# A change to a kernel

A Trainium2 kernel in raw Bass. Each change is traced through the code before it is run; then its result is given, and at the end why.

## The inputs

From the reference program:

~~~python
D_MODEL = 2048
BATCH = 1
SEQ = 256
DEPTH = 1
CONV_DIM = D_MODEL
CONV_WIDTH = 3
GDN_K_HEADS = 16
GDN_V_HEADS = 32
GDN_K_DIM = D_MODEL // GDN_K_HEADS
GDN_V_DIM = D_MODEL // GDN_V_HEADS
GDN_QK_WIDTH = GDN_K_HEADS * GDN_K_DIM
GDN_V_WIDTH = GDN_V_HEADS * GDN_V_DIM
GDN_CONV_WIDTH = 4
GDN_CHUNK = 64
FOX_HEADS = 16
FOX_DIM = D_MODEL // FOX_HEADS
FOX_WIDTH = FOX_HEADS * FOX_DIM
Q_BLOCK = 128
D_FF = 4 * D_MODEL
LN_EPS = 1e-5
NORM_EPS = 1e-6
DEEPNORM_ALPHA = (2 * DEPTH) ** 0.25
DEEPNORM_BETA = (8 * DEPTH) ** -0.25
SPLIT_SIZES = (CONV_DIM, CONV_DIM, CONV_DIM,
               GDN_QK_WIDTH, GDN_QK_WIDTH, GDN_V_WIDTH, GDN_V_WIDTH,
               GDN_V_HEADS, GDN_V_HEADS,
               FOX_WIDTH, FOX_WIDTH, FOX_WIDTH, FOX_HEADS,
               D_MODEL, D_MODEL, D_MODEL)
IN_WIDTH = sum(SPLIT_SIZES)
kernel_name = 'hybrid_conv_gdn_fox_gated_merge_deepnorm_adaln'
~~~

The reference program's inputs, by name, type and shape:

~~~text
x: float32 [1, 256, 2048]
c: float32 [1, 2048]
w_ada: float32 [1, 2048, 12288]
b_ada: float32 [1, 12288]
w_in: float32 [1, 2048, 26704]
conv_w: float32 [1, 3, 2048]
gdn_conv_w: float32 [1, 4, 6144]
gdn_a_log: float32 [1, 32]
gdn_dt_bias: float32 [1, 32]
gdn_norm_w: float32 [1, 64]
fox_f_bias: float32 [1, 16]
w_branch_a: float32 [1, 2048, 2048]
w_branch_b: float32 [1, 2048, 2048]
w_branch_c: float32 [1, 2048, 2048]
w_o: float32 [1, 2048, 2048]
ln1_g: float32 [1, 2048]
ln1_b: float32 [1, 2048]
w_ff1: float32 [1, 2048, 8192]
w_ff2: float32 [1, 8192, 2048]
ln2_g: float32 [1, 2048]
ln2_b: float32 [1, 2048]
~~~

## The kernel

This version passes the check below. Parts that the changes do not touch are left out, as marked.

~~~python
import concourse.bass as bass
from concourse import mybir
from contextlib import ExitStack
import math
F32 = mybir.dt.float32
F32R = mybir.dt.float32r
ALU = mybir.AluOpType
ACT = mybir.ActivationFunctionType
P = 128
S = 256
MT = S // P
D = 2048
KT = D // P
NC = 512
NCH = D // NC
BPC = NC // P
UK = 2
UPJ = KT // UK
RAWS = 4
PARTS = 4
FENCES = 4
LEAD = 3
DFF = 4 * D
VH = 32
DV = D // VH
CH = 64
NCK = S // CH
FH = 16
KPC = BPC
VPC = NC // DV
PAIRS = KPC // 2
LEVELS = 5
TAPS_A, TAPS_G = 3, 4
LN_EPS, NORM_EPS = 1e-5, 1e-6
LOG_TERMS = 8
ALPHA = 2.0 ** 0.25
BIG = 1e30
NMOD = 6 * NCH
NMOD_FIRST = 2 * NCH
OFF_CB, OFF_CC, OFF_CH = 0, D, 2 * D
OFF_GQ, OFF_GK, OFF_GV, OFF_GZ = 3 * D, 4 * D, 5 * D, 6 * D
OFF_BA = 7 * D
OFF_FQ = 7 * D + 2 * VH
OFF_FK, OFF_FV, OFF_F = OFF_FQ + D, OFF_FQ + 2 * D, OFF_FQ + 3 * D
OFF_MA = OFF_F + FH
NSM = 2 * VH + FH
MAIN_JOBS = (OFF_GQ, OFF_GK, OFF_GV, OFF_GZ, OFF_FQ, OFF_FK, OFF_FV, OFF_CC, OFF_CH, OFF_CB)
J_GQ, J_GK, J_GV, J_GZ, J_FQ, J_FK, J_FV, J_CC, J_CH, J_CB = range(10)
MAIN_UNITS = len(MAIN_JOBS) * UPJ
MODS = (NMOD - NMOD_FIRST) // NCH
MAIN_RAW = MAIN_UNITS + MODS * UPJ
MOD_AFTER = (*range(3, 11), 15, 16, 24, 25, *range(35, 43), *range(49, 61))
R_MAIN = NMOD_FIRST * UPJ
R_MERGE = R_MAIN + NCH * MAIN_RAW
R_OUT = R_MERGE + 3 * NCH * 2 * UPJ
R_FF = R_OUT + NCH * UPJ
J_MERGE = NCH * len(MAIN_JOBS)
J_OUT = J_MERGE + 3 * NCH * 2
J_FF = J_OUT + NCH
FFQ = DFF // D
FF_JOBS = 2 * NCH
MOD_BANK = (0, 0, 3, 3)
def mod_after(u):
    return MOD_AFTER.index(u) if u in MOD_AFTER else None
def raw_place(u):
    return u + sum(mod_after(v) is not None for v in range(min(u, MAIN_UNITS)))
def plain_place(u):
    return u
class Signal:
    def __init__(self, sem, per):
        self.sem, self.per, self.made = sem, per, 0
    def value(self, i, k):
        return i * self.per + k
class Order:
    def __init__(self, eng, sem):
        self.eng, self.sem, self.base, self.i, self.pad, self.n, self.last = eng, sem, 0, 0, 0, 0, None
    def begin(self, i, pad):
        self.i, self.pad, self.n, self.last = i, pad, 0, None
    def do(self, ins, sig=None, k=None):
        if sig is None:
            self.n += 1
            ins.then_inc(self.sem, 1)
            self.last = (self.sem, self.i * self.pad + (self.base + self.n))
        else:
            sig.made += 1
            ins.then_inc(sig.sem, 1)
            self.last = (sig.sem, sig.value(self.i, k))
    def do_count(self, ins, sem, value):
        ins.then_inc(sem, 1)
        self.last = (sem, value)
    def after(self):
        if self.last is not None:
            self.eng.wait_ge(self.last[0], self.last[1])
            self.last = None
    def end(self, passes=1):
        assert self.n <= self.pad, (self.n, self.pad)
        self.after()
        if self.n:
            self.eng.wait_ge(self.sem, self.i * self.pad + (self.base + self.n))
        if self.pad > self.n:
            self.eng.sem_inc(self.sem, self.pad - self.n)
        self.base += passes * self.pad
        self.i = 0
def layer_program(nc, x, c, w_ada, b_ada, w_in, conv_w, gdn_conv_w, gdn_a_log, gdn_dt_bias,
# ... lines 105 to 107 left out
    with ctx:
        base = (nc.sbuf_base + 31) // 32 * 32
        top = [0]
        def sb(name, shape, dt=F32, at=None):
            size = (4 * math.prod(shape[1:]) + 31) // 32 * 32
            if at is None:
                at = top[0]
                top[0] += size
            assert base + at + size <= nc.sbuf_usable_end, (name, at, size, nc.sbuf_usable_end)
            return nc.alloc_sbuf_tensor_at(name, shape, dt, offset=base + at)
        def flat(t):
            return t[:, :, :].rearrange("p a b -> p (a b)")
# ... lines 120 to 125 left out
        QC = sb("QC", [P, BPC, S])
        KC = sb("KC", [P, BPC, S])
        VC = sb("VC", [P, BPC, S])
        FV = VC[:, :, :].rearrange("p (m b) s -> p m (b s)", m=MT)
        SZ = sb("SZ", [P, MT, NC])
        ktok = sb("ktok", [P, MT, NC])
        vtok = sb("vtok", [P, MT, NC])
        FQ = sb("FQ", [P, BPC, S])
        FK = sb("FK", [P, BPC, S])
        at0 = top[0]
        X = [dict() for _ in range(2)]
        for e in range(2):
# ... lines 138 to 145 left out
            X[e]["O1"] = X[e]["V"][:, 0, :]
        y_at = top[0]
        yT = [sb(f"y_{b}_T", [P, KT, S]) for b in "abc"]
        ident = sb("ident", [P, P])
        ones = sb("ones", [P, P])
        upper = sb("upper", [P, P])
        chunk_upper = sb("chunk_upper", [P, P])
        level_mask = sb("level_mask", [P, LEVELS + 1, P])
        causal_big = sb("causal_big", [P, P])
        mod = sb("mod", [P, 6 * KT])
        bada = sb("bada", [P, 6 * KT])
        c_act = sb("c_act", [P, KT])
        lnc_at = top[0]
        top[0] += 4 * 2 * KT
        cwg = sb("cwg", [P, TAPS_G, 3 * KT])
        cwa = sb("cwa", [P, TAPS_A, KT])
# ... lines 162 to 165 left out
        cur = sb("cur", [P, 5, MT, VPC])
        cur_cd = sb("cur_cd", [P, NCK, VPC])
        cur_f = sb("cur_f", [P, MT, KPC])
        cur_cwg = sb("cur_cwg", [P, 3, TAPS_G, BPC])
        cur_cwa = sb("cur_cwa", [P, TAPS_A, BPC])
        eps_b = sb("eps_b", [P, 3])
        fmax = sb("fmax", [P, 2, MT * KPC])
        rms = sb("rms", [P, MT * VPC])
        macc = sb("macc", [P, 2, NC])
        stage = sb("stage", [P, MT, NC])
        chunk_ones = sb("chunk_ones", [P, P], at=top[0] - 4 * MT * NC)
        half_rows = sb("half_rows", [P, 2, P], at=top[0] - 4 * MT * NC + 4 * P)
        SC = sb("SC", [P, KPC, 3 * P], at=at0)
        BI = sb("BI", [P, KPC, 3 * P], at=at0 + 4 * KPC * 3 * P)
        PT = sb("PT", [P, KPC, 3 * P], at=at0 + 8 * KPC * 3 * P)
        osq = [X[1]["T"], X[1]["TT"]]
        norm_tmp = [flat(X[e][n]) for n in ("B", "T") for e in range(2)]
        x_sb = sb("x_sb", [P, MT, D], at=y_at)
        uT = sb("uT", [P, KT, S], at=y_at + 16384)
# ... lines 185 to 188 left out
        lnc = sb("lnc", [P, 2, KT], at=lnc_at)
        log_s = sb("log_s", [P, MT, NSM], at=tmp_at)
        log_s2 = sb("log_s2", [P, MT, NSM], at=tmp_at + 4 * MT * NSM)
        gpar = sb("gpar", [P, 2 * VH + FH], at=y_at + 41984)
        z_hi = sb("z_hi", [P, KT, S], F32R, at=tmp_at)
        z_lo = sb("z_lo", [P, KT, S], F32R, at=tmp_at + 16384)
        merged = sb("merged", [P, MT, D], at=tmp_at + 32768)
        sig = sb("sig", [P, MT, NC], at=tmp_at + 49152)
        gated = sb("gated", [P, MT, NC], at=tmp_at + 53248)
        x1 = sb("x1", [P, MT, D], at=y_at)
        xr = sb("xr", [P, MT, D], at=y_at + 16384)
        gate_b = sb("gate_b", [P, D], at=y_at + 32768)
        ln_g = sb("ln_g", [P, D], at=y_at + 40960)
        ln_b = sb("ln_b", [P, D], at=tmp_at + 49152)
        gate2_b = sb("gate2_b", [P, D], at=tmp_at + 32768)
        ff_part = sb("ff_part", [P, MT, NC], at=tmp_at + 32768 + 8192)
        stats = sb("stats", [P, MT, NCH, 6], at=tmp_at + 57344)
        aggr = sb("aggr", [P, MT, 2], at=tmp_at + 57344 + 256)
        rstd = sb("rstd", [P, MT], at=tmp_at + 57344 + 288)
        acc = [ctx.enter_context(nc.psum_tensor(f"acc{p}", [P, MT, NC], F32)) for p in range(2)]
        bank = [ctx.enter_context(nc.psum_tensor(f"bank{p}", [P, NC], F32)) for p in range(4)]
        def signal(name, per=1):
            return Signal(ctx.enter_context(nc.semaphore(name)), per)
        raw_ready = [signal(f"raw_ready{s}") for s in range(RAWS)]
        raw_free, hi_ready, lo_ready, units_used = (
            signal(n) for n in ("raw_free", "hi_ready", "lo_ready", "units_used"))
        acc_free = [signal(f"acc_free{p}") for p in range(2)]
        own = {n: ctx.enter_context(nc.semaphore(f"{n}_order")) for n in ("act", "dve", "pool")}
        met = {n: signal(f"{n}_met") for n in ("pe", "act", "dve", "pool")}
        c_in, x_in, p_in, g_in, ws_in, ln_in, stored, slots_granted = (
            signal(n) for n in ("c_in", "x_in", "p_in", "g_in", "ws_in", "ln_in", "stored", "slots_granted"))
        N = {}
        for name, per in dict(
                ident_made=1, masks_made=1, c_turned_in=1, c_made=1, x_turned=1, x_copied=1, rows_turned=1, rows_in=1,
                macc_first=1, mcol_first=1, mod_first=1, u_even=1, u_odd=1,
                u_hi_made=1, u_lo_made=1, small_done=1, small_in=1, small_neg=1, small_exp=1, small_sp=1, logs_made=1,
                sums_done=1, sums_in=1, decay_left=1, ln_var=1, ln_rstd=1, out_made=1,
                macc_ready=MODS, mcol_done=MODS, mod_made=MODS,
                turned=3, cur_made=1, tap_made=3, conv_made=3, silu_made=3, sq_made=1, ssq_done=1, rn_made=1, qk_made=1,
                tok_done=2, k_tok_in=1, v_tok_in=1,
                kk_done=4, gb_done=4, d_made=4, decay_made=4, low_made=4, it_made=4, it_masked=4,
                low_turned=4, l_made=4, b_made=4 * (LEVELS + 1), t1_made=4, t1_turned=4, tt1_made=4,
                v_done=4 * LEVELS, v_made=4 * LEVELS, d_done=4 * LEVELS,
                tt_made=4 * LEVELS, t_made=4 * (LEVELS - 1), kb_made=4, vb_made=4,
                wt_done=4, wt_made=4, u_done=4, uu_made=4,
                ws_done=4 * NCK, qs_done=4 * NCK, vs_made=4 * NCK, o1_made=4 * NCK,
                in_done=4 * NCK, su_done=4 * NCK, s_made=4 * NCK, s_zero=4, o_made=4 * NCK,
                osq_made=MT, rms_in=1, rms_out=1, rms_used=1, yb_tok=MT, yb_turned=1, yb_made=1,
                f_turned=2, f_made=2, cum_done=1, bias_made=1, scores_done=1, fmax_made=1,
                scored=1, fexp_made=1, finv_made=1, prob_made=1, prob_turned=1, probT_made=1, yc_done=1, yc_made=1,
                c_turned=3, cc_made=1, ch_made=1, conv3_made=1, ya_made=1,
                y_hi=1, y_lo=1, z_turned=1, z_hi_made=1, z_lo_made=1, gate_done=1, gate_made=1,
                merged_made=1, ln_scaled=1, xhat_made=1, xhat_turned=1, u2_even=1, u2_odd=1, u2_hi=1, u2_lo=1,
                base_made=1, squared=NCH, h_turned=NCH, h_hi=NCH, h_lo=UPJ).items():
            N[name] = signal(name, per)
        fences = {n: signal(f"{n}_fence", FENCES) for n in ("pe", "act", "dve", "pool")}
        block = ctx.enter_context(nc.Block())
        w_in_t = w_in[0].rearrange("(k p) n -> p k n", p=P)
        w_ada_t = w_ada[0].rearrange("(k p) n -> p k n", p=P)
        w_br_t = [w[0].rearrange("(k p) n -> p k n", p=P) for w in (w_branch_a, w_branch_b, w_branch_c)]
        w_o_t = w_o[0].rearrange("(k p) n -> p k n", p=P)
        w_ff1_t = w_ff1[0].rearrange("(k p) n -> p k n", p=P)
        w_ff2_t = w_ff2[0].rearrange("(k p) n -> p k n", p=P)
        def meet(eng, me, n, order=None):
            if order is not None:
                order.after()
            eng.sem_inc(met[me].sem, 1)
            for other in met:
                if other != me:
                    eng.wait_ge(met[other].sem, n)
        def fence(eng, me, i, n, order=None, meanwhile=None):
            if order is not None:
                order.after()
            eng.sem_inc(fences[me].sem, 1)
            if meanwhile is not None:
                meanwhile()
            for other in fences:
                if other != me:
                    eng.wait_ge(fences[other].sem, fences[other].value(i, n))
        def halves_of(t, l, which):
            return t[:, :, :].rearrange("p q (b h c) -> p q b h c", h=2, c=2 << l)[:, :, :, which, :]
        def d_halves(e, which, l):
            packed = bank[2 + e][:, which * 4 * CH:(which + 1) * 4 * CH]
            return packed.rearrange("p (q b c) -> p q b c", q=4, c=2 << l)
        def d_half(e, which, q, l):
            return d_halves(e, which, l)[:, q]
        def u2(g, which):
            t = stage[:, g % 2, :]
            return t.rearrange("p (a b) -> p a b", a=2) if which == 2 else t[:, which * S:(which + 1) * S]
        def job_wait(eng, j):
            eng.wait_ge(units_used.sem, j * UPJ + (PARTS + UPJ))
        @block.sync
        def _(sp):
            def load(r, rl, src, k0, col):
                if not isinstance(col, int):
                    col = sp.snap(col)
                if not isinstance(k0, int):
                    k0 = sp.snap(k0)
                sp.wait_ge(raw_free.sem, r + 1)
                sp.sem_inc(slots_granted.sem, 1)
                sp.dma_start(raw[:, rl % RAWS, :, :], src[:, bass.ds(k0, UK), bass.ds(col, NC)]
                             ).then_inc(raw_ready[rl % RAWS].sem, 16)
# ... lines 291 to 321 left out
            for m in range(MT):
                sp.wait_ge(N["out_made"].sem, m + 1)
                sp.dma_start(out[0, m * P:(m + 1) * P, :], x1[:, m, :]).then_inc(stored.sem, 16)
            sp.wait_ge(stored.sem, 16 * MT)
        @block.gpsimd
        def _(pool):
# ... lines 328 to 342 left out
            def keep(t, pattern, start, cm, fill=0.0, op=ALU.is_ge):
                o.do(g.affine_select(out=t, in_=t, compare_op=op, fill=fill, base=start, pattern=pattern,
                                     channel_multiplier=cm))
                o.after()
# ... lines 347 to 366 left out
                def wait(name, k):
                    pool.wait_ge(N[name].sem, N[name].value(i, k))
# ... lines 369 to 374 left out
                        def scale_by(n, width):
                            return cur[:, n, :, 2 * k:2 * k + 2].unsqueeze(3).broadcast_to([P, MT, 2, width])
# ... lines 377 to 435 left out
        def _(act):
            o = Order(act, own["act"])
            a = nc.scalar
            def activate(dst, src, func, name=None, k=None, **kw):
                o.do(a.activation(dst, src, func, **kw), N[name] if name else None, k)
            def hi_unit(n, u, r, rl):
                act.wait_ge(raw_ready[rl % RAWS].sem, r)
                act.wait_ge(units_used.sem, n + 1)
                a.activation(w_hi[:, u % PARTS, :, :], raw[:, rl % RAWS, :, :], ACT.Copy).then_inc(hi_ready.sem, 1)
            def slots(i, units, unit0, raws, raw0, place, count):
                def one():
                    s = count[0]
                    count[0] += 1
                    if s % 2 and s // 2 < units:
                        u = s // 2 + LEAD
                        rl = place(u)
                        hi_unit(i * units + (unit0 + u), u, i * (16 * raws // RAWS) + 16 * ((raw0 + rl) // RAWS + 1), rl)
                def go_on(times=1):
                    for _ in range(times):
                        one()
                return go_on
            act.dma_start(rows[0:KT, 4, :], c[0].rearrange("(r p) -> r p", p=P)).then_inc(c_in.sem, 16)
            act.dma_start(x_sb[:, :, :], x[0].rearrange("(m p) n -> p m n", p=P)).then_inc(x_in.sem, 16)
            act.dma_start(rows[0:6 * KT, 0, :], b_ada[0].rearrange("(r p) -> r p", p=P)).then_inc(p_in.sem, 16)
            for n, src in enumerate((ln1_g, ln1_b)):
                act.dma_start(rows[KT * (n + 1):KT * (n + 2), 4, :], src[0].rearrange("(r p) -> r p", p=P)).then_inc(p_in.sem, 16)
            taps_rows = gdn_conv_w[0].rearrange("w (r p) -> (w r) p", p=P)
            for h in range(2):
                act.dma_start(rows[0:96, 1 + h, :], taps_rows[96 * h:96 * h + 96, :]).then_inc(p_in.sem, 16)
            act.dma_start(rows[0:TAPS_A * KT, 3, :], conv_w[0].rearrange("w (r p) -> (w r) p", p=P)).then_inc(p_in.sem, 16)
            for at, n, src in ((0, VH, gdn_a_log), (VH, VH, gdn_dt_bias), (2 * VH, FH, fox_f_bias)):
                act.dma_start(gpar[:, at:at + n], src[0].partition_broadcast(P)).then_inc(g_in.sem, 16)
            act.dma_start(norm_w[:, :], gdn_norm_w[0].partition_broadcast(P)).then_inc(g_in.sem, 16)
            act.dma_start(ws[:, :, 0:2 * VH], w_in_t[:, :, OFF_BA:OFF_BA + 2 * VH]).then_inc(ws_in.sem, 16)
            act.dma_start(ws[:, :, 2 * VH:NSM], w_in_t[:, :, OFF_F:OFF_F + FH]).then_inc(ws_in.sem, 16)
            o.begin(0, 60)
            act.wait_ge(N["c_turned_in"].sem, 1)
# ... lines 473 to 484 left out
            def make_hi(g):
                act.wait_ge(N["u_odd"].sem, g + 1)
                act.wait_ge(N["u_even"].sem, g + 1)
                activate(u_hi[:, 2 * g:2 * g + 2, :], uT[:, 2 * g:2 * g + 2, :], ACT.Copy, "u_hi_made", g + 1)
# ... lines 489 to 495 left out
            for u in range(LEAD):
                hi_unit(u, u, 16 * ((R_MAIN + u) // RAWS + 1), u)
            act.wait_ge(g_in.sem, 16 * 4)
            activate(gpar[:, 0:VH], gpar[:, 0:VH], ACT.Exp)
            act.wait_ge(N["small_done"].sem, 1)
# ... lines 501 to 515 left out
            with act.Fori(0, NCH) as i:
# ... lines 517 to 519 left out
                def wait(name, k):
                    act.wait_ge(N[name].sem, N[name].value(i, k))
                def until(job):
                    while count[0] < (job + 1) * KT:
                        next_slot()
                def take_job(job, dst, func=ACT.Copy):
                    until(job)
                    job_wait(act, i * len(MAIN_JOBS) + job)
                    o.do_count(a.activation(dst, acc[job % 2][:, :, :], func),
                               acc_free[job % 2].sem, i * (len(MAIN_JOBS) // 2) + (job // 2 + 2))
# ... lines 530 to 650 left out
                for h in range(2):
                    activate(yT[1][:, bass.ds(i * BPC + 2 * h, 2), :],
                             bank[h][:, :].rearrange("p (a b) -> p a b", a=2), ACT.Copy,
                             *(("yb_made", 1) if h else ()))
                wait("finv_made", 1)
                for f in range(KPC):
                    for t in range(MT):
                        s_ = SC[:, f, t * P:(1 + 2 * t) * P]
                        activate(s_, s_, ACT.Copy, *(("prob_made", 1) if (f, t) == (KPC - 1, MT - 1) else ()),
                                 scale=fmax[:, 1, MT * f + t:MT * f + t + 1])
                next_slot(2)
                next_slot()
                wait("prob_turned", 1)
                for f in range(KPC):
                    activate(PT[:, f, :], bank[f][:, 0:3 * P], ACT.Copy, *(("probT_made", 1) if f == KPC - 1 else ()))
                next_slot(4)
                for n, job in ((1, J_CH), (2, J_CB)):
                    wait("c_turned", n)
                    if n == 1:
                        for h in range(2):
                            activate(FQ[:, 2 * h:2 * h + 2, :].rearrange("p a b -> p (a b)"), bank[h][:, :], ACT.Copy,
                                     *(("cc_made", 1) if h else ()))
                    take_job(job, stage[:, :, :])
                    next_slot(2)
                assert count[0] >= 2 * MAIN_UNITS
                o.end(NCH)
            meet(act, "act", 1, o)
            def hi_split(dst, src, name, first):
                for n in range(4):
                    activate(dst[:, 4 * n:4 * n + 4, :], src[:, 4 * n:4 * n + 4, :], ACT.Copy, name, first + n)
            for b in range(3):
                o.begin(0, 10)
                if b:
                    job_wait(act, J_MERGE + 2 * NCH * b - 1)
                hi_split(z_hi, yT[b], "y_hi", 4 * b + 1)
                o.end()
                with act.Fori(0, NCH) as i:
                    o.begin(i, 10)
                    count = [0]
                    next_slot = slots(i, 2 * UPJ, J_MERGE * UPJ + b * 2 * UPJ * NCH, 2 * UPJ,
                                      R_MERGE + b * 2 * UPJ * NCH, plain_place, count)
                    for _ in range(KT + 1):
# ... lines 693 to 695 left out
                    act.wait_ge(acc_free[1].sem, i + (j // 2 + 1))
                    o.do_count(a.activation(sig[:, :, :], acc[0][:, :, :], ACT.Sigmoid),
                               acc_free[0].sem, i + (j // 2 + 2))
                    while count[0] < 4 * UPJ:
                        next_slot()
                    o.end(NCH)
            act.wait_ge(N["y_lo"].sem, 3 * 4)
            act.dma_start(x1[:, :, :], x[0].rearrange("(m p) n -> p m n", p=P)).then_inc(ln_in.sem, 16)
            act.dma_start(ln_g[:, :], ln1_g[0].partition_broadcast(P)).then_inc(ln_in.sem, 16)
            o.begin(0, 40)
            for n in range(8):
                act.wait_ge(N["z_turned"].sem, n + 1)
                activate(z_hi[:, 2 * n:2 * n + 2, :], bank[n % 4][:, :].rearrange("p (a b) -> p a b", a=2), ACT.Copy, "z_hi_made", n + 1)
            act.wait_ge(N["merged_made"].sem, 3 * NCH)
            act.dma_start(ln_b[:, :], ln1_b[0].partition_broadcast(P)).then_inc(ln_in.sem, 16)
            def gate_rows(which, dst):
                for n in range(NCH):
                    act.wait_ge(N["gate_done"].sem, which * NCH + n + 1)
                    activate(dst[:, n * NC:(n + 1) * NC], bank[n][:, :], ACT.Copy, "gate_made", which * NCH + n + 1)
            gate_rows(0, gate_b)
            o.end()
            with act.Fori(0, NCH // 2) as i:
                count = [0]
                next_slot = slots(i, 2 * UPJ, J_OUT * UPJ, 2 * UPJ, R_OUT, plain_place, count)
                while count[0] < 4 * UPJ:
                    next_slot()
            def ln_scale(which):
                act.wait_ge(N["ln_var"].sem, (which + 1) * MT)
                activate(rstd[:, :], aggr[:, :, 1], ACT.Ln, bias=eps_b[:, 2:3])
                o.after()
                activate(rstd[:, :], rstd[:, :], ACT.Exp, "ln_rstd", which + 1, scale=-0.5)
            o.begin(0, 60)
            gate_rows(1, gate2_b)
            ln_scale(0)
            def make_hi(g):
                act.wait_ge(N["u2_even"].sem, g + 1)
                act.wait_ge(N["u2_odd"].sem, g + 1)
                activate(u_hi[:, 2 * g:2 * g + 2, :], u2(g, 2), ACT.Copy, "u2_hi", g + 1)
            for g in range(KT // 2):
                k = 2 * g
                act.wait_ge(N["xhat_turned"].sem, k + 1)
                if g >= 2:
# ... lines 738 to 745 left out
            with act.Fori(0, FFQ) as i:
# ... lines 747 to 749 left out
                for j in range(NCH):
# ... lines 751 to 761 left out
                    for h in range(2):
                        activate(z_hi[:, 4 * j + 2 * h:4 * j + 2 * h + 2, :],
                                 bank[2 * (j % 2) + h][:, :].rearrange("p (a b) -> p a b", a=2), ACT.Copy,
                                 *(("h_hi", j + 1) if h else ()))
                while count[0] < FF_JOBS * KT:
                    next_slot()
                o.end(FFQ)
            act.wait_ge(N["base_made"].sem, 1)
            act.dma_start(ln_g[:, :], ln2_g[0].partition_broadcast(P)).then_inc(ln_in.sem, 16)
            act.dma_start(ln_b[:, :], ln2_b[0].partition_broadcast(P)).then_inc(ln_in.sem, 16)
            o.begin(0, 20)
            ln_scale(1)
            o.end()
        @block.vector
        def _(dve):
            o = Order(dve, own["dve"])
            v = nc.vector
            def tt(dst, in0, in1, op, name=None, k=None):
                o.do(v.tensor_tensor(dst, in0, in1, op), N[name] if name else None, k)
            def ts(dst, in0, s1, s2, op0, op1=ALU.bypass, name=None, k=None):
                o.do(v.tensor_scalar(dst, in0, s1, s2, op0, op1), N[name] if name else None, k)
            def stt(dst, in0, scalar, in1, op0, op1, name=None, k=None):
                o.do(v.scalar_tensor_tensor(dst, in0, scalar, in1, op0, op1), N[name] if name else None, k)
            def copy(dst, src, name=None, k=None):
                o.do(v.tensor_copy(dst, src), N[name] if name else None, k)
            def lo_unit(n, u, rl):
                dve.wait_ge(hi_ready.sem, n + 1)
                dve.wait_ge(units_used.sem, n + 1)
                v.tensor_tensor(w_lo[:, u % PARTS, :, :], raw[:, rl % RAWS, :, :], w_hi[:, u % PARTS, :, :],
                                ALU.subtract).then_inc(lo_ready.sem, 1)
                dve.wait_ge(lo_ready.sem, n + 1)
                dve.sem_inc(raw_free.sem, 1)
            def mod_unit(m, r, rl, into):
                dve.wait_ge(raw_ready[rl % RAWS].sem, r)
                for q in range(UK):
                    k = UK * m + q
                    src = raw[:, rl % RAWS, q, :]
                    o.after()
                    if k == 0:
                        ts(into, src, c_act[:, 0:1], None, ALU.mult)
                    else:
                        stt(into, src, c_act[:, k:k + 1], into, ALU.mult, ALU.add)
                o.after()
                dve.sem_inc(raw_free.sem, 1)
            def slots(i, units, unit0, raws, raw0, place, count):
                def one():
                    s = count[0]
                    count[0] += 1
                    if s % 2 and s // 2 < units:
                        u = s // 2 + LEAD
                        rl = place(u)
                        lo_unit(i * units + (unit0 + u), u, rl)
                        m = mod_after(u) if place is raw_place and u < MAIN_UNITS else None
                        if m is not None:
                            n = m // UPJ
                            if m % UPJ == 0 and n >= 2:
                                dve.wait_ge(N["mcol_done"].sem, N["mcol_done"].value(i, n - 1))
                            rl += 1
                            mod_unit(m % UPJ, i * (16 * raws // RAWS) + 16 * ((raw0 + rl) // RAWS + 1), rl, macc[:, n % 2, :])
                            if m % UPJ == UPJ - 1:
                                dve.sem_inc(N["macc_ready"].sem, 1)
                def go_on(times=1):
                    for _ in range(times):
                        one()
                return go_on
# ... lines 827 to 845 left out
            def make_lo(g):
                dve.wait_ge(N["u_hi_made"].sem, g + 1)
                tt(u_lo[:, 2 * g:2 * g + 2, :], uT[:, 2 * g:2 * g + 2, :], u_hi[:, 2 * g:2 * g + 2, :], ALU.subtract, "u_lo_made", g + 1)
# ... lines 849 to 857 left out
            dve.wait_ge(N["small_in"].sem, 1)
            dve.wait_ge(g_in.sem, 16 * 4)
            def both(t):
                return t.unsqueeze(1).broadcast_to([P, MT, t.shape[1]])
# ... lines 862 to 897 left out
            with dve.Fori(0, NCH) as i:
# ... lines 899 to 901 left out
                def wait(name, k):
                    dve.wait_ge(N[name].sem, N[name].value(i, k))
                def until(job):
                    while count[0] < (job + 1) * KT:
                        next_slot()
                def taps(dst, srcs, w, ntap, sig_name, sig_k, between=0, first=0):
                    for n in range(first, ntap):
                        o.after()
                        for b in range(BPC):
                            tap = ntap - 1 - n
                            last = n == ntap - 1 and b == BPC - 1
                            args = (sig_name, sig_k) if last else (None, None)
                            if n == 0:
                                ts(dst[:, b, :], srcs(b), w(b, tap), None, ALU.mult, name=args[0], k=args[1])
                            else:
                                stt(dst[:, b, n:S], srcs(b)[:, 0:S - n], w(b, tap), dst[:, b, n:S], ALU.mult, ALU.add, *args)
                        next_slot(between)
                def mod_columns(n):
                    wait("mcol_done", n + 1)
                    at = i * (MODS * BPC) + (NMOD_FIRST + n) * BPC
                    tt(mod[:, bass.ds(at, BPC)], bank[MOD_BANK[n]][:, 0:BPC], bada[:, bass.ds(at, BPC)], ALU.add, "mod_made", n + 1)
                def halves(n):
                    return lambda b: bank[n + b // 2][:, (b % 2) * S:(b % 2 + 1) * S]
# ... lines 925 to 962 left out
                        def over_heads(lo):
                            a = bank[e][:, lo:lo + MT * P].rearrange("p (t c) -> p t c", t=MT)
                            return a.unsqueeze(2).broadcast_to([P, MT, 2, P])
# ... lines 966 to 1091 left out
                for h in range(2):
                    tt(yT[0][:, bass.ds(i * BPC + 2 * h, 2), :].rearrange("p a b -> p (a b)"),
                       FK[:, 2 * h:2 * h + 2, :].rearrange("p a b -> p (a b)"), bank[h][:, :], ALU.mult, *(("ya_made", 1) if h else ()))
                next_slot()
                assert count[0] >= 2 * MAIN_UNITS
                o.end(NCH)
            o.begin(0, 8)
            scale2 = mod[:, 4 * KT:5 * KT]
            ts(scale2, scale2, 1.0, None, ALU.add)
            o.after()
            tt(lnc[:, :, :], lnc[:, :, :], scale2.unsqueeze(1).broadcast_to([P, 2, KT]), ALU.mult)
            o.after()
            tt(lnc[:, 1, :], lnc[:, 1, :], mod[:, 3 * KT:4 * KT], ALU.add)
            o.end()
            meet(dve, "dve", 1, o)
            for b in range(3):
                for n in range(4):
                    dve.wait_ge(N["y_hi"].sem, 4 * b + n + 1)
                    tt(z_lo[:, 4 * n:4 * n + 4, :], yT[b][:, 4 * n:4 * n + 4, :], z_hi[:, 4 * n:4 * n + 4, :], ALU.subtract, "y_lo", 4 * b + n + 1)
                with dve.Fori(0, NCH) as i:
                    o.begin(i, 4)
# ... lines 1113 to 1130 left out
            for n in range(8):
                dve.wait_ge(N["z_hi_made"].sem, n + 1)
                tt(z_lo[:, 2 * n:2 * n + 2, :].rearrange("p a b -> p (a b)"), bank[n % 4][:, :],
                   z_hi[:, 2 * n:2 * n + 2, :].rearrange("p a b -> p (a b)"), ALU.subtract, "z_lo_made", n + 1)
            dve.wait_ge(ln_in.sem, 16 * 3)
            o.begin(0, 4)
            ts(ln_g[:, :], ln_g[:, :], ALPHA, None, ALU.mult)
            ts(ln_b[:, :], ln_b[:, :], ALPHA, None, ALU.mult, name="ln_scaled", k=1)
            o.end()
            dve.wait_ge(N["gate_made"].sem, NCH)
            with dve.Fori(0, NCH // 2) as i:
                o.begin(i, 8)
                count = [0]
                next_slot = slots(i, 2 * UPJ, J_OUT * UPJ, 2 * UPJ, R_OUT, plain_place, count)
                for j in range(2):
                    while count[0] < (j + 1) * KT:
                        next_slot()
                    job_wait(dve, i * 2 + (J_OUT + j))
                    cols = bass.ds(i * (2 * NC) + j * NC, NC)
                    gb = gate_b[:, cols].unsqueeze(1).broadcast_to([P, MT, NC])
                    o.do_count(v.tensor_tensor(xr[:, :, cols], acc[j][:, :, :], gb, ALU.mult), acc_free[j].sem, i + (J_OUT // 2 + 2))
                    o.after()
# ... lines 1153 to 1158 left out
            o.begin(0, 60)
            def ln_statistics(which):
                for m in range(MT):
                    o.do(v.bn_aggr(aggr[:, m, :], stats[:, m, :, :].rearrange("p a b -> p (a b)")), N["ln_var"], which * MT + m + 1)
                dve.wait_ge(N["ln_rstd"].sem, which + 1)
            ln_statistics(0)
            for n in range(NCH):
# ... lines 1166 to 1168 left out
            def make_lo(g):
                dve.wait_ge(N["u2_hi"].sem, g + 1)
                tt(u_lo[:, 2 * g:2 * g + 2, :], u2(g, 2), u_hi[:, 2 * g:2 * g + 2, :], ALU.subtract, "u2_lo", g + 1)
# ... lines 1172 to 1211 left out
            ln_statistics(1)
            dve.wait_ge(ln_in.sem, 16 * 5)
            for m in range(MT):
                stt(xr[:, m, :], xr[:, m, :], aggr[:, m, 0:1], ln_g[:, :], ALU.subtract, ALU.mult)
# ... lines 1216 to 1219 left out
        def _(pe):
            t_ = nc.tensor
            def mm(dst, lhsT, rhs, start=True, stop=True):
                return t_.matmul(dst, lhsT, rhs, start=start, stop=stop)
            def turn(dst, src):
                return t_.transpose(dst, src, ident[:, :])
            def k_tile(n, u, q, dst, j, left):
# ... lines 1227 to 1240 left out
            def slots(i, units, unit0, count, left):
                def one():
                    s = count[0]
                    count[0] += 1
                    if s < 2 * units:
                        job = s // KT
                        k_tile(i * units + (unit0 + s // 2), s // 2, s % 2, job % 2,
                               i * (units // UPJ // 2) + (unit0 // UPJ + job) // 2 + 1, left(job, s))
                def go_on(times=1):
                    for _ in range(times):
                        one()
                return go_on
# ... lines 1253 to 1255 left out
            pe.sem_inc(N["mcol_first"].sem, 2)
            pe.wait_ge(c_in.sem, 16)
            pe.wait_ge(N["ident_made"].sem, 1)
            t_.transpose(bank[1][:, 0:KT], rows[0:KT, 4, :], ident[0:KT, 0:KT]).then_inc(N["c_turned_in"].sem, 1)
            pe.wait_ge(x_in.sem, 16)
            for n in range(8):
                if n >= 2:
# ... lines 1263 to 1267 left out
                last.then_inc(N["x_turned"].sem, 1)
            pe.wait_ge(p_in.sem, 16 * 6)
            for n, (at, r) in enumerate(((0, 96), (96, 96), (192, 96), (288, 48), (336, 3 * KT))):
                last = t_.transpose(bank[0][:, at:at + r], rows[0:r, n, :], ident[0:r, 0:r])
# ... lines 1272 to 1274 left out
            for n in range(NMOD_FIRST):
# ... lines 1276 to 1279 left out
                last.then_inc(N["mcol_first"].sem, 1)
            pe.wait_ge(ws_in.sem, 32)
            pe.wait_ge(N["x_copied"].sem, 8)
            for k in range(KT):
# ... lines 1284 to 1297 left out
            with pe.Fori(0, NCH) as i:
                count = [0]
                next_slot = slots(i, MAIN_UNITS, 0, count, lambda job, s: (u_hi, u_lo))
                def wait(name, k):
                    pe.wait_ge(N[name].sem, N[name].value(i, k))
                def until(job):
                    while count[0] < (job + 1) * KT:
                        next_slot()
                def wait_taken(job):
                    pe.wait_ge(acc_free[job % 2].sem, i * (len(MAIN_JOBS) // 2) + (job // 2 + 2))
                def turn_stage(b0, name, k):
                    for b in range(BPC):
                        for m in range(MT):
                            last = turn(bank[b0 + b // 2][:, (b % 2) * S + m * P:(b % 2) * S + (m + 1) * P],
                                        stage[:, m, b * P:(b + 1) * P])
                    last.then_inc(N[name].sem, 1)
                def mod_columns(n):
                    wait("macc_ready", n + 1)
                    for b in range(BPC):
                        last = mm(bank[MOD_BANK[n]][:, b:b + 1], macc[:, n % 2, b * P:(b + 1) * P], ones[:, 0:1])
                    last.then_inc(N["mcol_done"].sem, 1)
# ... lines 1319 to 1491 left out
                for f in range(KPC):
                    for n in range(3):
                        last = turn(bank[f][:, n * P:(n + 1) * P], SC[:, f, n * P:(n + 1) * P])
                last.then_inc(N["prob_turned"].sem, 1)
                next_slot(2)
# ... lines 1497 to 1520 left out
            for b in range(3):
                with pe.Fori(0, NCH) as i:
                    count = [0]
                    def merge_left(job, s):
                        if job == 0:
                            return u_hi, u_lo
                        if s % 4 == 0:
                            pe.wait_ge(N["y_lo"].sem, 4 * b + (s - KT) // 4 + 1)
                        return z_hi, z_lo
                    next_slot = slots(i, 2 * UPJ, J_MERGE * UPJ + b * 2 * UPJ * NCH, count, merge_left)
                    for _ in range(4 * UPJ):
                        next_slot()
            for n in range(8):
                pe.wait_ge(N["merged_made"].sem, 2 * NCH + n // 2 + 1)
                if n >= 4:
                    pe.wait_ge(N["z_lo_made"].sem, n - 3)
                for q in range(2):
                    k = 2 * n + q
                    for m in range(MT):
                        last = turn(bank[n % 4][:, q * S + m * P:q * S + (m + 1) * P], merged[:, m, k * P:(k + 1) * P])
                last.then_inc(N["z_turned"].sem, 1)
            def gate_rows(which, at):
                for n in range(NCH):
                    if which:
                        pe.wait_ge(N["gate_made"].sem, NCH)
                    for b in range(BPC):
                        k = at + n * BPC + b
                        last = mm(bank[n][:, b * P:(b + 1) * P], mod[:, k:k + 1].broadcast_to([P, P]), ident[:, :])
                    last.then_inc(N["gate_done"].sem, 1)
            pe.wait_ge(N["z_lo_made"].sem, 8)
            gate_rows(0, 2 * KT)
            with pe.Fori(0, NCH // 2) as i:
                count = [0]
                next_slot = slots(i, 2 * UPJ, J_OUT * UPJ, count, lambda job, s: (z_hi, z_lo))
                for _ in range(4 * UPJ):
                    next_slot()
            gate_rows(1, 5 * KT)
            pe.wait_ge(N["gate_made"].sem, 2 * NCH)
            for k in range(KT):
                pe.wait_ge(N["xhat_made"].sem, k // BPC + 1)
                if k >= 4:
                    pe.wait_ge(N["u2_odd" if k % 2 else "u2_even"].sem, k // 2 - 1)
                for m in range(MT):
                    last = turn(bank[k % 4][:, m * P:(m + 1) * P], x1[:, m, k * P:(k + 1) * P])
                last.then_inc(N["xhat_turned"].sem, 1)
            with pe.Fori(0, FFQ) as i:
                count = [0]
                def ff_left(job, s):
                    if job == 0 and s % 2 == 0:
                        pe.wait_ge(N["u2_lo"].sem, s // 2 + 1)
                    if job < NCH:
                        return u_hi, u_lo
                    if job == NCH and s % 2 == 0:
                        pe.wait_ge(N["h_lo"].sem, N["h_lo"].value(i, (s - NCH * KT) // 2 + 1))
                    return z_hi, z_lo
                next_slot = slots(i, FF_JOBS * UPJ, J_FF * UPJ, count, ff_left)
                for j in range(FF_JOBS):
                    while count[0] < (j + 1) * KT:
                        next_slot()
                    if j < NCH:
                        next_slot(2)
                        pe.wait_ge(N["squared"].sem, N["squared"].value(i, j + 1))
                        for b in range(BPC):
                            for m in range(MT):
                                last = turn(bank[2 * (j % 2) + b // 2][:, (b % 2) * S + m * P:(b % 2) * S + (m + 1) * P],
                                            stage[:, m, b * P:(b + 1) * P])
                        last.then_inc(N["h_turned"].sem, 1)
_INPUTS = ["x", "c", "w_ada", "b_ada", "w_in", "conv_w", "gdn_conv_w", "gdn_a_log", "gdn_dt_bias",
           "gdn_norm_w", "fox_f_bias", "w_branch_a", "w_branch_b", "w_branch_c", "w_o", "ln1_g", "ln1_b",
           "w_ff1", "w_ff2", "ln2_g", "ln2_b"]
def kernel(**inputs):
    import numpy as np
    import concourse.bacc as bacc
    from concourse.bass_utils import run_bass_kernel_spmd
    nc = bacc.Bacc("TRN2", target_bir_lowering=False, num_devices=1)
    arrays, args = {}, []
    for name in _INPUTS:
        arrays[f"in_{name}"] = np.ascontiguousarray(inputs[name])
        args.append(nc.dram_tensor(f"in_{name}", arrays[f"in_{name}"].shape, F32, kind="ExternalInput").ap())
    out = nc.dram_tensor("out_dram", (1, S, D), F32, kind="ExternalOutput").ap()
    layer_program(nc, *args, out)
    return run_bass_kernel_spmd(nc, [arrays], core_ids=[0]).results[0]["out_dram"]
~~~

## The check

Each version is built for the chip and then run in the instruction-level simulator with its race detector on. The run must end, and the outputs must be finite and agree with the reference within bounds. A version can fail by a data race, a semaphore race, a deadlock, NaN or inf, wrong values, a read of memory that it has not written, or a refusal by the build. The simulator fills memory that was never written with NaN and refuses most reads of bytes that still belong to an earlier tile. The race detector takes semaphore waits and drains, with what follows from them, as order. Queue order serves between TensorE's matmuls and transposes, except in the row-tile case below; on another engine it does not order a compute instruction's write after an earlier compute instruction's read, whatever the distance. It also counts as data races, when nothing orders them, two engines on one PSUM bank and 32-partition quadrant, reads included; two matmuls from different row tiles of one tiling mode into one bank and quadrant; and two Pool instructions in which different Q7 cores both read or both write the same 16 partitions, the cores being counted from each operand's start partition. A wait on an engine's compute instruction covers its earlier compute instructions. Most reads of SBUF or PSUM bytes last written under another tensor's name are refused, padding included.

## Change 1, to the kernel above

~~~diff
--- before.py
+++ after.py
@@ -172,6 +172,7 @@
         fmax = sb("fmax", [P, 2, MT * KPC])
         rms = sb("rms", [P, MT * VPC])
         macc = sb("macc", [P, 2, NC])
+        stage_at = top[0]
         stage = sb("stage", [P, MT, NC])
         chunk_ones = sb("chunk_ones", [P, P], at=top[0] - 4 * MT * NC)
         half_rows = sb("half_rows", [P, 2, P], at=top[0] - 4 * MT * NC + 4 * P)
@@ -195,6 +196,7 @@
         merged = sb("merged", [P, MT, D], at=tmp_at + 32768)
         sig = sb("sig", [P, MT, NC], at=tmp_at + 49152)
         gated = sb("gated", [P, MT, NC], at=tmp_at + 53248)
+        gate_r = sb("gate_r", [P, 2, P], at=stage_at)
         x1 = sb("x1", [P, MT, D], at=y_at)
         xr = sb("xr", [P, MT, D], at=y_at + 16384)
         gate_b = sb("gate_b", [P, D], at=y_at + 32768)
@@ -205,6 +207,7 @@
         stats = sb("stats", [P, MT, NCH, 6], at=tmp_at + 57344)
         aggr = sb("aggr", [P, MT, 2], at=tmp_at + 57344 + 256)
         rstd = sb("rstd", [P, MT], at=tmp_at + 57344 + 288)
+        gate_d = nc.dram_tensor("gate_d", (2, D), F32)
         acc = [ctx.enter_context(nc.psum_tensor(f"acc{p}", [P, MT, NC], F32)) for p in range(2)]
         bank = [ctx.enter_context(nc.psum_tensor(f"bank{p}", [P, NC], F32)) for p in range(4)]
         def signal(name, per=1):
@@ -215,8 +218,9 @@
         acc_free = [signal(f"acc_free{p}") for p in range(2)]
         own = {n: ctx.enter_context(nc.semaphore(f"{n}_order")) for n in ("act", "dve", "pool")}
         met = {n: signal(f"{n}_met") for n in ("pe", "act", "dve", "pool")}
-        c_in, x_in, p_in, g_in, ws_in, ln_in, stored, slots_granted = (
-            signal(n) for n in ("c_in", "x_in", "p_in", "g_in", "ws_in", "ln_in", "stored", "slots_granted"))
+        c_in, x_in, p_in, g_in, ws_in, ln_in, stored, slots_granted, gate_out, gate_in = (
+            signal(n) for n in ("c_in", "x_in", "p_in", "g_in", "ws_in", "ln_in", "stored", "slots_granted",
+                                "gate_out", "gate_in"))
         N = {}
         for name, per in dict(
                 ident_made=1, masks_made=1, c_turned_in=1, c_made=1, x_turned=1, x_copied=1, rows_turned=1, rows_in=1,
@@ -237,7 +241,7 @@
                 f_turned=2, f_made=2, cum_done=1, bias_made=1, scores_done=1, fmax_made=1,
                 scored=1, fexp_made=1, finv_made=1, prob_made=1, prob_turned=1, probT_made=1, yc_done=1, yc_made=1,
                 c_turned=3, cc_made=1, ch_made=1, conv3_made=1, ya_made=1,
-                y_hi=1, y_lo=1, z_turned=1, z_hi_made=1, z_lo_made=1, gate_done=1, gate_made=1,
+                gate_turned=1, y_hi=1, y_lo=1, z_turned=1, z_hi_made=1, z_lo_made=1,
                 merged_made=1, ln_scaled=1, xhat_made=1, xhat_turned=1, u2_even=1, u2_odd=1, u2_hi=1, u2_lo=1,
                 base_made=1, squared=NCH, h_turned=NCH, h_hi=NCH, h_lo=UPJ).items():
             N[name] = signal(name, per)
@@ -680,6 +684,11 @@
                     activate(dst[:, 4 * n:4 * n + 4, :], src[:, 4 * n:4 * n + 4, :], ACT.Copy, name, first + n)
             for b in range(3):
                 o.begin(0, 10)
+                if b == 1:
+                    act.wait_ge(N["gate_turned"].sem, 1)
+                    activate(gate_r[0:KT, :, :], bank[2][0:KT, 0:2 * P].rearrange("p (g c) -> p g c", g=2), ACT.Copy)
+                    o.after()
+                    act.dma_start(gate_d[:, :].rearrange("g (k c) -> k g c", c=P), gate_r[0:KT, :, :]).then_inc(gate_out.sem, 16)
                 if b:
                     job_wait(act, J_MERGE + 2 * NCH * b - 1)
                 hi_split(z_hi, yT[b], "y_hi", 4 * b + 1)
@@ -702,17 +711,15 @@
             act.wait_ge(N["y_lo"].sem, 3 * 4)
             act.dma_start(x1[:, :, :], x[0].rearrange("(m p) n -> p m n", p=P)).then_inc(ln_in.sem, 16)
             act.dma_start(ln_g[:, :], ln1_g[0].partition_broadcast(P)).then_inc(ln_in.sem, 16)
+            act.wait_ge(gate_out.sem, 16)
+            act.dma_start(gate_b[:, :], gate_d[0].partition_broadcast(P)).then_inc(gate_in.sem, 16)
             o.begin(0, 40)
             for n in range(8):
                 act.wait_ge(N["z_turned"].sem, n + 1)
                 activate(z_hi[:, 2 * n:2 * n + 2, :], bank[n % 4][:, :].rearrange("p (a b) -> p a b", a=2), ACT.Copy, "z_hi_made", n + 1)
             act.wait_ge(N["merged_made"].sem, 3 * NCH)
             act.dma_start(ln_b[:, :], ln1_b[0].partition_broadcast(P)).then_inc(ln_in.sem, 16)
-            def gate_rows(which, dst):
-                for n in range(NCH):
-                    act.wait_ge(N["gate_done"].sem, which * NCH + n + 1)
-                    activate(dst[:, n * NC:(n + 1) * NC], bank[n][:, :], ACT.Copy, "gate_made", which * NCH + n + 1)
-            gate_rows(0, gate_b)
+            act.dma_start(gate2_b[:, :], gate_d[1].partition_broadcast(P)).then_inc(gate_in.sem, 16)
             o.end()
             with act.Fori(0, NCH // 2) as i:
                 count = [0]
@@ -725,7 +732,6 @@
                 o.after()
                 activate(rstd[:, :], rstd[:, :], ACT.Exp, "ln_rstd", which + 1, scale=-0.5)
             o.begin(0, 60)
-            gate_rows(1, gate2_b)
             ln_scale(0)
             def make_hi(g):
                 act.wait_ge(N["u2_even"].sem, g + 1)
@@ -1137,7 +1143,7 @@
             ts(ln_g[:, :], ln_g[:, :], ALPHA, None, ALU.mult)
             ts(ln_b[:, :], ln_b[:, :], ALPHA, None, ALU.mult, name="ln_scaled", k=1)
             o.end()
-            dve.wait_ge(N["gate_made"].sem, NCH)
+            dve.wait_ge(gate_in.sem, 32)
             with dve.Fori(0, NCH // 2) as i:
                 o.begin(i, 8)
                 count = [0]
@@ -1530,6 +1536,11 @@
                     next_slot = slots(i, 2 * UPJ, J_MERGE * UPJ + b * 2 * UPJ * NCH, count, merge_left)
                     for _ in range(4 * UPJ):
                         next_slot()
+                if b == 0:
+                    pe.wait_ge(N["ya_made"].sem, NCH)
+                    for g, at in enumerate((2 * KT, 5 * KT)):
+                        last = turn(bank[2][0:KT, g * P:(g + 1) * P], mod[:, at:at + KT])
+                    last.then_inc(N["gate_turned"].sem, 1)
             for n in range(8):
                 pe.wait_ge(N["merged_made"].sem, 2 * NCH + n // 2 + 1)
                 if n >= 4:
@@ -1539,23 +1550,12 @@
                     for m in range(MT):
                         last = turn(bank[n % 4][:, q * S + m * P:q * S + (m + 1) * P], merged[:, m, k * P:(k + 1) * P])
                 last.then_inc(N["z_turned"].sem, 1)
-            def gate_rows(which, at):
-                for n in range(NCH):
-                    if which:
-                        pe.wait_ge(N["gate_made"].sem, NCH)
-                    for b in range(BPC):
-                        k = at + n * BPC + b
-                        last = mm(bank[n][:, b * P:(b + 1) * P], mod[:, k:k + 1].broadcast_to([P, P]), ident[:, :])
-                    last.then_inc(N["gate_done"].sem, 1)
             pe.wait_ge(N["z_lo_made"].sem, 8)
-            gate_rows(0, 2 * KT)
             with pe.Fori(0, NCH // 2) as i:
                 count = [0]
                 next_slot = slots(i, 2 * UPJ, J_OUT * UPJ, count, lambda job, s: (z_hi, z_lo))
                 for _ in range(4 * UPJ):
                     next_slot()
-            gate_rows(1, 5 * KT)
-            pe.wait_ge(N["gate_made"].sem, 2 * NCH)
             for k in range(KT):
                 pe.wait_ge(N["xhat_made"].sem, k // BPC + 1)
                 if k >= 4:
~~~

### Trace

1. Hunks in order.
 - `stage_at = top[0]` records the offset of `stage`.
 - `gate_r` [P, 2, P] is placed at `stage_at`, 1024 bytes over the first quarter of `stage`.
 - `gate_d` is a (2, 2048) DRAM tensor.
 - Semaphores `gate_out`, `gate_in` are new; `gate_turned` replaces `gate_done`, `gate_made`.
 - ACT at b == 1 copies `bank[2][0:16, 0:256]` to `gate_r`, then DMAs it to `gate_d`.
 - ACT later issues two broadcast DMAs, into `gate_b` and `gate2_b`; both ACT `gate_rows` calls go.
 - DVE waits `gate_in` 32 instead of `gate_made` 4.
 - PE after b == 0 transposes two 16-column groups of `mod` into `bank[2]`; its `gate_rows` calls and its `gate_made` 2*NCH wait go.

2. Values. The old code put `mod[p, at + 4n + b]` at column n*512 + b*128 + p, so gate[k*128 + p] = mod[p, at + k]. The new `turn(bank[2][0:KT, g * P:(g + 1) * P], mod[:, at:at + KT])` takes [128, 16] to [16, 128] with the 128 x 128 `ident`, whose size matches the input's 128 partitions. Row k, column p receives mod[p, at + k]. `"g (k c) -> k g c"` sends gate_r[k, g, c] to gate_d[g, k*128 + c]. For k = 0, 7, 15 the columns start at 0, 896, 1920. g = 0 is at = 32, g = 1 is at = 80, and rows 0 and 1 go to `gate_b` and `gate2_b`. The mapping is identical.

3. Are the columns of `mod` ready? `mod_columns` writes at i*16 + (8 + n)*4: i = 0 gives 32..47, i = 3 gives 80..95. PE waits `ya_made` 4, the DVE signal near the end of the fourth pass; the `mod_made` columns are written by DVE adds. Could such an add come after `ya_made` in program order? After the ya instructions the printed code has only `next_slot()` and `o.end(NCH)`, so the adds are earlier, and a wait covers earlier instructions. DVE's later write to `scale2` is columns 64..79, and its `lnc` add only reads 48..63; neither overlaps a write with the PE reads.

4. `bank[2]` before the transposes. ya reads banks 0 and 1, and earlier DVE reads of bank 2 are covered by `ya_made`. ACT's last printed bank use is the `cc_made` copy from banks 0 and 1; its bank 2 reads for `probT_made` precede it. ACT also runs `meet(act, "act", 1, o)` before the merge. PE's half of the meet lies in left-out lines; but DVE and ACT have both signalled past their reads, and `ya` depends on the later transposes which follow them in PE order. ACT's takes of `acc` for J_CB, which PE's b = 0 jobs must wait out through `acc_free`, also come after the `probT_made` copies. Ordered.

5. `bank[2]` afterwards. ACT waits `gate_turned` 1, posted by the second transpose, so both have landed. The next printed PE write is z_turned n = 2. Can it overlap ACT's read? ACT's `o.after()` waits for the copy, and only then come `y_hi` 5..8; DVE makes `y_lo` 5..8 from those; PE waits on `y_lo` in b = 1. The chain closes it. Meanwhile PE's merge matmuls go to `acc`, other banks, so there is no bank conflict.

6. ACT's order counter. At b == 1, `o.begin(0, 10)` then one unsignalled `activate` gives n = 1 and a wait of base + 1; `o.end()` adds 9. For b = 0 and 2 it adds 10. The total remains 10, so later bases agree, and only ACT increments this semaphore.

7. Does the `gate_turned` wait deadlock? PE needs b = 0's units only. ACT's b = 0 slots ran LEAD = 3 units ahead, through the first three of b = 1, and its last one needs `units_used` that PE supplies in b = 0. PE's `ya_made` wait depends on the finished main loop. Nothing PE needs sits behind ACT's wait, and the following `job_wait` already asked for those jobs.

8. `gate_r` against `stage`. The earlier `stage` readers are PE transposes, which precede `gate_turned` in queue order; the Trainium skill's TensorE page says matmuls complete in program order. The copy writes rows 0..15 whole, and the DMA reads exactly these under the same name, after `o.after()`. The next writers of `stage` are the `u2` groups after `xhat_turned`. DVE has by then passed `gate_in` 32, and ACT `gate_out` 16, so the DMA's read is over. `u2(g, 2)` and the FF transposes read `stage` after refilling it. Merge lines of DVE and Pool are left out; their printed buffers are `sig`, `gated`, `merged`.

9. `gate_d`. `act.wait_ge(gate_out.sem, 16)` stands before the first read. The DMA page of the Trainium skill makes the full 16 the sign that all data landed. That orders both broadcasts. `gate_in` is shared by two DMAs, but the only wait is 32, the sum, so no partial count can meet it.

10. `gate_b` at y_at + 32768..40960 lies over the lower half of `y_c_T` (32768..49152). Its DMA now starts before the z loop. Are the readers done? ACT waited `y_lo` 12, which follows `y_hi` 12: both readers of `yT[2]` have finished. DVE first reads `gate_b` in the out loop, after `gate_in` 32.

11. `gate2_b` at tmp_at + 32768..40960 overlaps the first half of `merged`, and its write moves from after the out matmuls to before them. PE's transposes are the last readers. ACT's loop waited `z_turned` 8 before, and `merged_made` 12 too, so all 32 transposes and all writers are through. `z_lo` ends at tmp_at + 32768 and does not overlap. No printed later instruction reads `merged`.

12. Removed waits. `gate_made` 2*NCH guarded banks 0..3 for the xhat transposes. Without gate matmuls the last bank readers are ACT's z_hi copies and DVE's z_lo subtractions; `pe.wait_ge(N["z_lo_made"].sem, 8)` stays and covers both. `gate2_b` consumers on DVE follow its own 32 wait. A reader on another engine would be in left-out lines.

13. DVE's 32 wait: ACT reaches the second broadcast after z_turned 8, which needs `z_lo_made` up to 4 from DVE's preceding loop. No cycle. `ln_in` still counts 48, then 80.

14. Legality. ACT reads PSUM at partition 0 in fp32; the DMAs touch SBUF and DRAM only. `gate_d` has no `kind`, and `gate_d[0]` indexes a handle directly; the Trainium skill does not say anything against either. `gate_r` takes no new space, and the semaphore total grows by one on about 150.

15. Forecast: no fault stands. The riskiest access is the early broadcast into `gate2_b` over `merged`; `act.wait_ge(N["z_turned"].sem, n + 1)` at n = 7 closes it. The remaining doubt is the builder's treatment of the DRAM tensor. The version is expected to pass.

Verdict before the run: it passes the check (chance of passing: 86 in 100).

### Result

The version passed the check.

## Why change 1 passed

A near version deadlocked:

~~~text
DeadlockException: Deadlock detected!
simulate(): machine quiescent with 23 timeline(s) still parked — deadlock:
  core 0 I-11158: parked on SemWait { wait: SyncWait { sync_type: semaphore, id: 233, ant_name: Some("z_lo_made"), wait_mode: sem_ge_imm, wait_value: Some(1), wait_reg: None }, receive_overhead_ns: 29 }
  core 0 I-1772: parked on SemWait { wait: SyncWait { sync_type: semaphore, id: 104, ant_name: Some("raw_free"), wait_mode: sem_ge_reg, wait_value: None, wait_reg: Some("SP_tmp_1769") }, receive_overhead_ns: 0 }
[cut]
~~~

From that version to this one:

~~~diff
--- before.py
+++ after.py
@@ -712,5 +712,5 @@
             act.dma_start(x1[:, :, :], x[0].rearrange("(m p) n -> p m n", p=P)).then_inc(ln_in.sem, 16)
             act.dma_start(ln_g[:, :], ln1_g[0].partition_broadcast(P)).then_inc(ln_in.sem, 16)
-            act.wait_ge(gate_out.sem, 32)
+            act.wait_ge(gate_out.sem, 16)
             act.dma_start(gate_b[:, :], gate_d[0].partition_broadcast(P)).then_inc(gate_in.sem, 16)
             o.begin(0, 40)
~~~

The place that could most easily have broken is the trip through DRAM. `gate_d` is written by one DMA, `gate_d[:, :].rearrange("g (k c) -> k g c", c=P)`, with `then_inc(gate_out.sem, 16)`, issued once at `b == 1`. `gate_out` therefore ends at 16, and `act.wait_ge(gate_out.sem, 16)` both orders the broadcast reads after the data has landed and can be met. The DMA page of the Trainium skill states the rule: only the full 16 means that all data landed. That one DMA supplies 16 comes from the code.

The near version waited for 32, and nothing adds the second 16. The part of the message shown does not print that wait, but the code gives the likely chain. ACT stops before its z loop, so `z_hi_made` is never raised and DVE never raises `z_lo_made`. PE, at n = 4 of the z transposes, needs `z_lo_made` 1, exactly the parked wait of I-11158. The parked `raw_free` wait of I-1772 likely follows, because DVE's `lo_unit` frees no more raw slots.

`gate_in` does reach 32, since two broadcasts increment it. The early write of `gate2_b` over `merged` is closed by ACT's wait for `z_turned` 8.

The trace in hindsight. Step 9 decided the case: the wait for 16 on `gate_out` stands before the first read of `gate_d`, and the 32 on `gate_in` is the sum of two DMAs. Step 13 already holds the path by which the near version stopped: DVE's z loop must supply `z_lo_made` for PE. Steps 4, 8 and 12 rested partly on left-out lines for PE's meet, the other users of `stage` and any other reader of `gate2_b`. The pass settles, for the checker, the open doubt of step 14 about `gate_d` without a `kind` and its indexing. A chip run was not run.

To carry over. When a broadcast through DRAM replaces on-chip work, count the DMAs that increment each new semaphore and compare 16 times that count with every wait value. Too high a value parks the waiting engine and all that needs its later instructions.
